# A change to a kernel

A Trainium2 kernel in raw Bass. Each change is traced through the code before it is run; then its result is given, and at the end why.

## The inputs

From the reference program:

~~~python
D_MODEL = 1024
BATCH = 1
SEQ = 256
DEPTH = 1
RET_HEADS = 4
RET_HEAD_DIM = D_MODEL // 2 // RET_HEADS
RET_WIDTH = RET_HEADS * RET_HEAD_DIM
RET_CHUNK = 128
DN_HEADS = 4
DN_HEAD_DIM = D_MODEL // 2 // DN_HEADS
DN_WIDTH = DN_HEADS * DN_HEAD_DIM
DN_CHUNK = 64
CONV_WIDTH = 4
ROPE_THETA = 10000.0
N_GROUPS = 4
EXPERTS_PER_GROUP = 8
N_EXPERTS = N_GROUPS * EXPERTS_PER_GROUP
TOP_K = 2
D_EXPERT = D_MODEL // 2
N_MOD = 6
NORM_EPS = 1e-6
IN_COLS = 4 * RET_WIDTH + 4 * DN_WIDTH + 2 * DN_HEADS
N_MIXERS = 4
EPS = 1e-6
POOL_WINDOWS = (2, 4, 8, 16)
POOL_GROUP = D_MODEL // len(POOL_WINDOWS)
S5_GROUP = 16
S5_GROUPS = D_MODEL // S5_GROUP
S5_STATE = 64
S5_DT_MIN = 1e-3
S5_DT_MAX = 1e-1
LRU_WIDTH = D_MODEL
LRU_BLOCKS = 4
LRU_BLOCK = LRU_WIDTH // LRU_BLOCKS
LRU_CONV = 4
LRU_C = 8.0
SB_HEADS = 16
SB_HEAD_DIM = D_MODEL // SB_HEADS
SB_Q_BLOCK = 128
FFN_HIDDEN = 2816
FFN_CONV = 3
_drawn_inputs = setup_inputs
def setup_inputs(seed=0):
    out = dict(first_inputs(seed))
    for name, value in second_inputs(seed + 1).items():
        if name != "x":
            out[name + "_2"] = value
    return out
def setup_inputs(seed=0):
    import zlib
    import numpy as np
    out = dict(_drawn_inputs(seed))
    spreads = {}
    factors = {'norm1_w': 3.449,
     'dn_norm_w': 4.595,
     'norm2_w': 3.37,
     'b_group': 23.52,
     'b_expert': 4.678,
     'final_norm_w': 102.77,
     'norm_mix_g_2': 74.585,
     'norm_ffn_g_2': 17.694,
     'pool_b_2': 123.33,
     'ffn_conv_b_2': 34.54}
    for name, (base, spread) in spreads.items():
        noise = np.random.default_rng([zlib.crc32(name.encode()), seed]).standard_normal(out[name].shape)
        drawn = base * np.exp(spread * noise) if base else spread * noise
        out[name] = __import__('jax').numpy.asarray(drawn.astype(out[name].dtype))
    for name, factor in factors.items():
        out[name] = (out[name] * factor).astype(out[name].dtype)
    return out
~~~

## The kernel

This version passes the check below. Parts that the changes do not touch are left out, as marked.

~~~python
from contextlib import ExitStack
import numpy as np
import concourse.bass as bass
from concourse import mybir
ALU = mybir.AluOpType
ACT = mybir.ActivationFunctionType
AX = mybir.AxisListType.X
F32 = mybir.dt.float32
F32R = mybir.dt.float32r
I32 = mybir.dt.int32
# ... lines 11 to 16 stand in the diff
MIDDLE = NE // 2
SMALL_LOADS = 12 * 16
WINDOWS = (2, 4, 8, 16)
SECOND = 1
FIRST = (0, 2)
class Tally:
    def __init__(self, sem):
        self.sem, self.n, self.at = sem, 0, {}
    def up(self, *name):
        self.n += 1
        if name:
            self.at[name] = self.n
        return self.sem, 1
    def now(self):
        return self.sem, self.n
    def of(self, *name):
        return self.sem, self.at[name]
class Banks:
    def __init__(self):
        self.turn, self.count, self.kept, self.at = 0, [0] * 8, set(), {}
# ... lines 37 to 41 left out
    def take(self, name, keep):
        while self.turn % 8 in self.kept:
            self.turn += 1
        b = self.turn % 8
        self.turn += 1
        self.count[b] += 1
        self.at[name] = (b, self.count[b])
        if keep:
            self.kept.add(b)
        return b, self.count[b]
class Slots:
    def __init__(self):
        self.count, self.at, self.before, self.inside = {}, {}, {}, {}
    def place(self, name, s, transfers=1):
        self.count[s] = self.count.get(s, 0) + transfers
        self.before[name] = self.inside.get(s)
        self.inside[s] = name
        self.at[name] = (s, self.count[s])
class Route:
    def __init__(self, sem, p, jobs, done, bank_free, banks):
        self.p, self.jobs = p, jobs
        self.mm = done
        self.high_rows, self.low_rows, self.spread_ready = (sem(p + n) for n in ("high_rows", "low_rows", "spread_ready"))
        self.picked, self.silu_done = sem(p + "picked"), sem(p + "silu_done")
        self.bank_free, self.banks = bank_free, banks
    def drained(self, *name):
        b, k = self.banks.at[name]
        return self.bank_free[b], k
# ... lines 70 to 73 left out
def constants():
    p = np.arange(128)
    out = {}
    out["ident"] = np.eye(128)
    out["sel"] = np.repeat((p[:, None] % 32 == 0) * 1.0, 128, axis=1)
    out["nhalf"] = np.full((128, 1), -0.5)
# ... lines 80 to 92 stand in the diff
    for h in range(4):
# ... lines 94 to 106 stand in the diff
    t = np.arange(256)[None, :]
    parts = []
    for w in WINDOWS:
        count = np.minimum(t + 1, w)
        band = np.where((t - s >= 0) & (t - s < w), 1.0 / count, 0.0) - (t == s)
        u = t[:, 128:]
        own = np.where((u - (s + 128) >= 0) & (u - (s + 128) < w), 1.0 / w, 0.0) - (u == s + 128)
        parts += [band, own]
    return np.ascontiguousarray(np.concatenate(parts, axis=1), np.float32)
def layout():
    at, out = 0, {}
# ... lines 118 to 121 left out
def program(nc, I, out):
    where, n_const = layout()
    ctx = ExitStack()
    with ctx:
        def sb(name, shape, dt=F32):
            return ctx.enter_context(nc.sbuf_tensor(name, shape, dt))
        def sem(name):
            return ctx.enter_context(nc.semaphore(name))
        C = sb("consts", [128, 258])
# ... lines 131 to 143 left out
        S = sb("S", [128, 3322])
# ... lines 145 to 148 left out
        def sa(name, shape):
            return room_a.enter_context(nc.sbuf_tensor(name, shape, F32))
        arena = sa("arena", [128, 3, 4096])
        proj = sa("proj", [128, 5, 2, 512])
        with ExitStack() as room_q:
            RQ = room_q.enter_context(nc.sbuf_tensor("RQ", [128, 8, 256], F32))
        RQr = room_a.enter_context(nc.sbuf_tensor("RQ_r", [128, 8, 256], F32R))
# ... lines 156 to 162 stand in the diff
        room_a.close()
        AH, AL = (sb(k, [128, 22, 256], F32R) for k in ("act_h", "act_l"))
        WH, WL = (sb(k, [128, 2, 2048], F32R) for k in ("w_h", "w_l"))
        HH, HL = (sb(k, [128, 8, 256], F32R) for k in ("h_h", "h_l"))
        held = nc.dram_tensor("held", (128, 1024), F32, kind="Internal").ap()
        held_r = nc.dram_tensor("held_r", (128, 1280), F32, kind="Internal").ap()
        PS = [ctx.enter_context(nc.psum_tensor(f"ps{i}", [128, 512], F32)) for i in range(8)]
        def cst(name):
            a, n = where[name]
            return C[:, a:a + n] if a < 258 else CB[:, a - 258:a - 258 + n]
# ... lines 173 to 190 left out
        def mid(ap, n=2):
            return ap.unsqueeze(1).to_broadcast([128, n, ap.shape[1]])
        def v4(ps):
            return ps[:, :].rearrange("p (h i) -> p h i", h=4)
# ... lines 195 to 199 left out
            return ap.to_broadcast([128, *shape])
        def tok(n):
# ... lines 202 to 217 stand in the diff
        VBT = qkv[:, 8:12, :].rearrange("p a b -> p (a b)").rearrange(by_heads, n=2, h=4)
        SQ = MX[:, :, :].rearrange("p n (a t) -> p (n a) t", t=256)
# ... lines 220 to 223 left out
        first_at = where["incl"][0] - 258
        w2_first = [CB[:, first_at:first_at + 1024], CB[:, first_at + 1024:first_at + 2048], gates[:, 1, :],
# ... lines 226 to 279 left out
        rows = hT[:, 5, :]
# ... lines 281 to 298 left out
        sv, both = small(2), small(4).rearrange("p (n q) -> p n q", n=2)
# ... lines 300 to 309 left out
        mm, vd, ad, gd = (Tally(sem(n)) for n in ("matmuls_done", "vector_done", "scalar_done", "gpsimd_done"))
        bank_free = [sem(f"bank_free{b}") for b in range(8)]
        banks = Banks()
        slots = [ring[:, i, :] for i in range(R)] + [arena[:, i, :] for i in range(3)]
        slot_full = [sem(f"slot_full{s}") for s in range(R + 3)]
        half_full = [sem(f"half_full{s}") for s in range(R + 3)]
# ... lines 316 to 326 left out
        def part_views(s):
            kind, i, half = parts[s]
# ... lines 329 to 342 left out
        first_a, first_b, second_in = sem("first_down_a"), sem("first_down_b"), sem("second_down")
# ... lines 344 to 352 left out
        def drained(*name):
            b, k = banks.at[name]
            return bank_free[b], k
        (const_in, stacks_in, mods_in, consts2_in, x_in, early_in, small_in, gains_in,
         stored) = (sem(n) for n in ("const_in", "stacks_in", "mods_in", "consts2_in", "x_in", "early_in", "small_in",
                                     "gains_in", "stored"))
        ada_half = sem("ada_half")
        crep_ready, rows_ready, qk_ready, vn_ready, dn_rows, x1_ready = (
            sem(n) for n in ("crep_ready", "rows_ready", "qk_ready", "vn_ready", "dn_rows", "x1_ready"))
        chosen, places_ready, ffn_rows, split_ready, act_ready = (
            sem(n) for n in ("chosen", "places_ready", "ffn_rows", "split_ready", "act_ready"))
        silu_c, qkv_act, qk_squared, softplus_step, qk_exp, exp_decay, head_sq = (
            sem(n) for n in ("silu_c", "qkv_act", "qk_squared", "softplus_step", "qk_exp", "exp_decay", "head_sq"))
        gate_exp, second_sq, mix_rows, w_high, tap_ready, act_high = (
            sem(n) for n in ("gate_exp", "second_sq", "mix_rows", "w_high", "tap_ready", "act_high"))
        pow_ready, gate_rows, decay_ready, masked_ready, rotated, ret_rows, z_weighted, angles = (
# ... lines 369 to 374 stand in the diff
        split_high, split_low, rows_high, rows_low, mixed_high, gate2_in = (
            sem(n) for n in ("split_high", "split_low", "rows_high", "rows_low", "mixed_high", "gate2_in"))
        first_sq, third_sq, weighted_half, pool_scaled = (sem(n) for n in ("first_sq", "third_sq", "weighted_half", "pool_scaled"))
        main = Route(sem, "", [(e, 0) for e in range(NE)], mm, bank_free, banks)
        more = Route(sem, "more_", [(e, blk) for e in range(NE) for blk in range(1, NBLK)],
                     Tally(sem("more_matmuls_done")), [sem(f"more_bank_free{b}") for b in range(8)], Banks())
        more_full, more_used = [sem(f"more_full{i}") for i in range(3)], {}
        more_vd = Tally(sem("more_vector_done"))
        spilled, restored = sem("spilled"), sem("restored")
        more_places_ready, more_shares_ready = sem("more_places_ready"), sem("more_shares_ready")
        def tensor_program(pe):
            def take(*name, keep=False):
                b, k = banks.take(name, keep)
                if k > 1:
                    pe.wait_ge(bank_free[b], k - 1)
                return PS[b]
            def turn_over(n):
                b = banks.next()
                if banks.count[b]:
                    pe.wait_ge(bank_free[b], banks.count[b])
                for _ in range(n):
                    pe.matmul(PS[b][:, 0:256], ident, C[:, 0:256], start=True, stop=True)
            def four(name, lhs, rhs, keep=False):
                ps = take(*name, keep=keep)
# ... lines 399 to 404 stand in the diff
                    i = pe.transpose(ps[:, h * 128:(h + 1) * 128], src(h), ident)
                i.then_inc(*mm.up(*name))
            def four_chunks(ps, s, n, kind, first=False, final=False):
                half = parts[s][2]
                _, high, low = part_views(s)
                w = (low if kind == 1 else high).rearrange("p (k c) -> p k c", k=4)
                for k in range(4):
                    rows_k = hTr[:, 4 * half + k, tok(n)] if kind == 2 else row_high[half][:, k, tok(n)]
# ... lines 413 to 448 left out
            pe.transpose(ps[:, 0:56], stacks[0:56, 0, :], ident[0:56, 0:56]).then_inc(*mm.up("cols"))
# ... lines 450 to 501 left out
            pe.wait_ge(consts2_in, 16)
            for n in range(2):
                i = pe.matmul(ps[:, 8 * n:8 * n + 8], ab_turned[:, tok(n)], cst("ab_sum"), start=True, stop=True)
            i.then_inc(*mm.up("ab_sum"))
# ... lines 506 to 576 left out
            def queries(n):
                if n == 0:
                    pe.wait_ge(qk_ready, 2)
                four(("att", n), lambda h: qkv[:, 4 + h, tok(n)], lambda h: qkv[:, h, tok(n)])
            for n in range(2):
                four(("bt", n), lambda h: BR[:, n, h, :], lambda h: ident)
            pe.wait_ge(qk_ready, 1)
            for n in range(2):
# ... lines 585 to 601 stand in the diff
                    ada(7)
                elif level == 2:
                    project(3)
                elif level == 3:
                    project(5)
                elif level == 4:
# ... lines 608 to 610 left out
                elif level == 6:
                    project(6)
                for n in range(2):
# ... lines 614 to 622 stand in the diff
                    project(4)
                    ada(4)
                elif level == 3:
                    ada(5)
                elif level == 4:
                    turn_rotated(1)
                    ada(6)
                elif level == 5:
# ... lines 631 to 637 left out
            pe.wait_ge(*drained("xt", 6, 0))
            pe.wait_ge(*drained("xt", 6, 1))
# ... lines 640 to 747 left out
            def places():
# ... lines 749 to 817 left out
        def tensor_experts(pe, E, acc, low, high, aside, before_first, behind_first):
            end = NE if E is main else high
            def take(*name, keep=False):
                b, k = E.banks.take(name, keep)
                if k > 1:
                    pe.wait_ge(E.bank_free[b], k - 1)
                return PS[b]
# ... lines 825 to 836 left out
            def up(i):
                u1, half1, full1 = expert_weights(E, "w1", i)
                u3, half3, full3 = expert_weights(E, "w3", i)
                ps = take("up", i)
                for k in range(8):
                    if k % 4 == 0:
                        pe.wait_ge(*E.drained("pick", i // 2, k // 4))
                        pe.wait_ge(*(half1 if k == 0 else full1))
                    pe.matmul(ps[0:SLOTS, :], XTe[i % 2][:, k, :], u1[:, k, :], start=(k == 0), stop=(k == 7))
                    if k % 4 == 0:
                        pe.wait_ge(*(half3 if k == 0 else full3))
                    t = pe.matmul(ps[64:64 + SLOTS, :], XTe[i % 2][:, k, :], u3[:, k, :], start=(k == 0), stop=(k == 7))
                    if k == 3:
                        t.then_inc(*E.mm.up("up_half", i))
                t.then_inc(*E.mm.up("up", i))
# ... lines 852 to 882 left out
            def combine_last(i):
                pe.wait_ge(*E.drained("down", i))
                for n in range(2):
                    for j in range(2):
                        own = slice(64 * j, 64 * j + 64)
# ... lines 888 to 915 left out
        def tensor_last(pe, take, turn_over):
# ... lines 917 to 992 left out
            for h in range(22, 33):
                wh = WH[:, h % 2, :].rearrange("p (c n) -> p c n", c=2)
                wl = WL[:, h % 2, :].rearrange("p (c n) -> p c n", c=2)
                turns = [(k, a) for k in range(2) for a in range(4)]
# ... lines 997 to 1008 left out
        def vector_program(ve):
            pow_at = [0]
            def full(*name):
                ve.wait_ge(*mm.of(*name))
                return PS[banks.at[name][0]]
            def free(*name):
                return bank_free[banks.at[name][0]], 1
# ... lines 1016 to 1029 left out
            def lower(s):
                src, high, low = part_views(s)
                ve.wait_ge(split_high, s + 1)
                ve.tensor_tensor(low, src, high.bitcast(F32), ALU.subtract).then_inc(split_low, 1)
# ... lines 1034 to 1081 left out
            ve.tensor_copy(ab, full("ab_sum")[:, 0:16].rearrange("p (n h) -> p n h", n=2)).then_inc(*free("ab_sum"))
            ve.wait_ge(*drained("ab_sum"))
            ve.wait_ge(early_in, 48)
            ve.tensor_tensor(z, ab[:, :, 0:4], mid(dtb), ALU.add).then_inc(*vd.up("z"))
# ... lines 1086 to 1094 left out
            ve.scalar_tensor_tensor(gl, z, -1.0, mid(eal), ALU.mult, ALU.mult).then_inc(*vd.up())
# ... lines 1096 to 1108 left out
            ve.wait_ge(exp_decay, 1)
            ve.tensor_tensor(BE, EG, beta, ALU.mult).then_inc(*vd.up())
            for n in range(2):
# ... lines 1112 to 1114 left out
                for h in range(4):
                    i = ve.tensor_scalar(DEC[:, n, h, :], ps[:, h * 128:(h + 1) * 128], GC[:, n, h:h + 1], 0.0,
                                         ALU.subtract, ALU.min)
                i.then_inc(*free("dec", n))
# ... lines 1119 to 1130 stand in the diff
                    ve.wait_ge(*mm.of("rq", 1, 1))
                ve.tensor_tensor(WT[:, h, 0:256], ps[:, 0:256], dec_r[:, h, :], ALU.mult)
                ve.tensor_tensor(WT[:, h, 256:384], ps[:, 256:384], dec_r[:, h, 0:128],
# ... lines 1134 to 1139 stand in the diff
                ve.tensor_reduce(ss[:, 4 * n + 4:4 * n + 8], junk, AX, ALU.add).then_inc(*vd.up("head_sum", turn))
            def head_scale(turn, n, o):
                r4 = rr[:, 4 * n + 4:4 * n + 8]
# ... lines 1143 to 1153 stand in the diff
            queries(0)
            lower(2)
            for level in range(1, 7):
                if level == 1:
# ... lines 1158 to 1172 stand in the diff
                    lower(5)
                elif level == 3:
                    gate_total(4)
                    gate_total(5)
                elif level == 5:
# ... lines 1178 to 1184 left out
            ve.tensor_tensor(UK, v4(ps), DEC[:, 0, :, 127:128].to_broadcast([128, 4, 128]), ALU.mult).then_inc(*free("u0"))
            head_sums(1, 0, mixed(0, 0))
            head_scale(1, 0, OR[0])
            ve.tensor_copy(ST, v4(full("st"))).then_inc(*free("st"))
            lower(8)
            ve.tensor_tensor(VN, v4(full("vn")), heads_bc(BE[:, 1, :]), ALU.mult).then_inc(*free("vn"))
            ve.wait_ge(*drained("vn"))
            ve.tensor_tensor(VN, VBT[:, 1], VN, ALU.subtract).then_inc(vn_ready, 1)
# ... lines 1193 to 1195 left out
            ve.tensor_copy(U1, v4(full("u1"))).then_inc(*free("u1"))
            ve.wait_ge(ret_rows, 2)
            ve.tensor_tensor(OR[1], v4(full("oq")), heads_bc(EG[:, 1, :]), ALU.mult).then_inc(*free("oq"))
# ... lines 1199 to 1201 left out
            ve.tensor_tensor(OR[1], OR[1], v4(ps), ALU.add).then_inc(*free("o1"))
            column_total(4)
            def mixed_low(n, g):
                ps = full("m_turned", n, g)
                ve.wait_ge(mixed_high, 2 * g + n + 1)
                ve.tensor_tensor(hTr[:, 4 * g:4 * g + 4, tok(n)], ps[:, :].rearrange("p (c t) -> p c t", c=4),
                                 row_high[g][:, :, tok(n)].bitcast(F32), ALU.subtract).then_inc(*free("m_turned", n, g))
# ... lines 1209 to 1274 left out
            ve.tensor_tensor(sc_g, sc_g, mid(cst("rev4")), ALU.mult).then_inc(*vd.up())
# ... lines 1276 to 1314 left out
            def places():
# ... lines 1316 to 1318 left out
                    ve.tensor_scalar(Q[i], cst("places"), slot[:, k, n:n + 1], cst("ids")[:, i:i + 1], ALU.is_equal,
                                     ALU.mult).then_inc(places_ready, 1)
# ... lines 1321 to 1323 left out
                ve.tensor_scalar(of_block(row_of, 0), ps[:, 0:NE], SPARE, None, ALU.add).then_inc(*free("places", 0))
# ... lines 1325 to 1331 left out
                    ve.tensor_scalar(Q[i], cst("places"), slot[:, k, n:n + 1], gate[:, k, n:n + 1], ALU.is_equal,
                                     ALU.mult).then_inc(shares_ready, 1)
# ... lines 1334 to 1343 left out
                    ve.tensor_scalar(Q[i], cst("places"), slot[:, k, n:n + 1], cst("ids")[:, i:i + 1], ALU.is_equal,
                                     ALU.mult).then_inc(more_places_ready, 1)
# ... lines 1346 to 1350 left out
                    ve.tensor_scalar(Q[i], cst("places"), slot[:, k, n:n + 1], gate[:, k, n:n + 1], ALU.is_equal,
                                     ALU.mult).then_inc(more_shares_ready, 1)
# ... lines 1353 to 1411 left out
        def vector_experts(ve, E, end, aside, places, gate_values, behind_first, middle):
            def full(*name):
                ve.wait_ge(*E.mm.of(*name))
                return PS[E.banks.at[name][0]]
            def free(*name):
                return E.bank_free[E.banks.at[name][0]], 1
            def up(i):
                ps = full("up", i)
                ve.wait_ge(E.silu_done, i + 1)
                if i > 1:
                    ve.wait_ge(*E.mm.of("turn_h", i - 2))
                ve.tensor_tensor(HD[i % 2], SL[i % 2], ps[64:64 + SLOTS, :], ALU.mult).then_inc(*free("up", i))
# ... lines 1424 to 1438 left out
            def low_part(i):
                for j in range(2):
                    own, other = slice(64 * j, 64 * j + 64), slice(64 - 64 * j, 128 - 64 * j)
# ... lines 1442 to 1592 left out
        def scalar_program(ac):
            def full(*name):
                ac.wait_ge(*mm.of(*name))
                return PS[banks.at[name][0]]
            def free(*name):
                return bank_free[banks.at[name][0]], 1
# ... lines 1599 to 1612 left out
            def ada(j):
# ... lines 1614 to 1625 left out
                else:
                    ac.copy(dst, ps[:, :]).then_inc(*free("ada", j))
# ... lines 1628 to 1634 left out
            for g in range(2):
                for n in range(2):
                    ac.wait_ge(*drained("x_turned", n, g))
                ac.copy(row_high[g], hT[:, 4 * g:4 * g + 4, :]).then_inc(rows_high, 1)
            def higher(s):
                kind, i, _ = parts[s]
                src, high, _ = part_views(s)
                ac.wait_ge(*filled((kind, i)))
                if s > 1:
                    ac.wait_ge(*mm.of("part", s - 2))
                ac.copy(high, src).then_inc(split_high, 1)
# ... lines 1646 to 1656 left out
            ac.wait_ge(*drained("ab_sum"))
# ... lines 1658 to 1675 left out
            ac.activation(EG, GC, ACT.Exp).then_inc(exp_decay, 1)
            higher(1)
            for n in range(2):
                ac.wait_ge(*drained("dec", n))
                ac.activation(DEC[:, n], DEC[:, n], ACT.Exp).then_inc(exp_decay, 1)
# ... lines 1681 to 1689 left out
            def turn_rotated(seg):
                for n in range(2):
                    ps = full("rq", seg, n)
                    ac.copy(RQ[:, 4 * seg:4 * seg + 4, tok(n)], v4(ps)).then_inc(*free("rq", seg, n))
            def head_squares(junk, o):
                ac.activation(junk, o, ACT.Square).then_inc(head_sq, 1)
            def retained(n):
# ... lines 1697 to 1699 left out
                ac.copy(OR[n], v4(ps)).then_inc(*free("ret", n))
# ... lines 1701 to 1708 left out
            ac.copy(KT, v4(full("kt"))).then_inc(*free("kt"))
            for level in range(1, 7):
                for n in range(2):
# ... lines 1712 to 1718 stand in the diff
                    higher(4)
                    project(0, 0)
# ... lines 1721 to 1723 left out
                elif level == 3:
# ... lines 1725 to 1740 left out
            def turn_mixed(n, g):
                ps = full("m_turned", n, g)
                ac.copy(row_high[g][:, :, tok(n)], ps[:, :].rearrange("p (c t) -> p c t", c=4)).then_inc(mixed_high, 1)
# ... lines 1744 to 1753 left out
            ac.copy(OR[0], v4(full("o0"))).then_inc(*free("o0"))
# ... lines 1755 to 1765 left out
            def turned(n):
                ps = full("x1_turned", n, 0)
                ac.copy(hT[:, 0:4, tok(n)], ps[:, :].rearrange("p (c t) -> p c t", c=4)).then_inc(*free("x1_turned", n, 0))
# ... lines 1769 to 1788 left out
            def aside(i):
# ... lines 1790 to 1794 left out
                if i == FIRST_GAIN - 2:
                    ac.wait_ge(gains_in, 64)
                    ac.wait_ge(gains_zeroed, 2)
                    ac.copy(gain_parts[0:4, :], gain_in).then_inc(gains_high, 1)
                q = i - FIRST_GAIN
                if 0 <= q < 8:
                    row = GAINS[q // 2][1]
                    ac.copy(row[:, col_range(q % 2)], full("gain", q)[:, :]).then_inc(*free("gain", q))
# ... lines 1803 to 1821 left out
        def scalar_experts(ac, E, end, aside, middle):
            def up(i):
                ac.wait_ge(*E.mm.of("up", i))
                ps = PS[E.banks.at["up", i][0]]
                if i > 1:
                    ac.wait_ge(*E.drained("up", i - 2))
                ac.activation(SL[i % 2], ps[0:SLOTS, :], ACT.Silu).then_inc(E.silu_done, 1)
            def high(i):
# ... lines 1830 to 1832 left out
                for j in range(2):
                    own = slice(64 * j, 64 * j + 64)
# ... lines 1835 to 1852 left out
        def scalar_last(ac, full, free, row_squares):
# ... lines 1854 to 1863 left out
            def mix(n):
                ac.wait_ge(*vd.of("norms", n))
                ac.wait_ge(second_sq, n + 1)
                ac.activation(MX[:, n, :], V[n], ACT.Copy, scale=both[:, n, 1:2]).then_inc(mix_rows, 1)
            def high(h):
# ... lines 1869 to 1873 left out
                ac.copy(dst, src).then_inc(w_high, 1)
# ... lines 1875 to 1889 left out
            for n in range(2):
                for g in range(2):
                    ps = full("f_turned", n, g)
                    ac.copy(HH[:, 4 * g:4 * g + 4, tok(n)], ps[:, :].rearrange("p (c t) -> p c t", c=4)).then_inc(act_high, 1)
# ... lines 1894 to 1905 left out
            def act_top(h):
                ac.wait_ge(gated, h + 1)
                ac.copy(AH[:, h, :], TH[:, 2 * (h % 4), :]).then_inc(act_high, 1)
# ... lines 1909 to 1926 left out
        def gpsimd_program(po):
            def power(scale, eps_val, src, tmp):
                m, y, _ = tmp
                po.tensor_scalar(m, src, scale, eps_val, ALU.mult, ALU.add).then_inc(*gd.up())
                po.wait_ge(*gd.now())
# ... lines 1932 to 1934 left out
                power(1.0 / 1024, 1e-6, ss[:, n:n + 1], [q[:, 0:1] for q in tms[n]])
            def head_power(turn, n):
# ... lines 1937 to 1942 stand in the diff
                row_power("x_sq", n, n=n)
            po.wait_ge(*vd.of("gates"))
# ... lines 1945 to 1947 left out
            po.wait_ge(*mm.of("dn", 2, 3))
            for g in range(2):
# ... lines 1950 to 1964 stand in the diff
            def rotate(seg, n):
                pv = proj[:, seg, n, :].rearrange("p (h a f) -> p h a f", h=4, a=2)
                x1, x2 = pv[:, :, 0, :], pv[:, :, 1, :]
                cb, sb_ = mid(cs[:, n, :], 4), mid(sn[:, n, :], 4)
# ... lines 1969 to 1973 left out
                for q, (xa, tr) in enumerate(((x1, cb), (x2, sb_), (x2, cb), (x1, sb_))):
                    po.tensor_tensor(rt[q], xa, tr, ALU.mult).then_inc(*gd.up())
                po.wait_ge(*gd.now())
                po.tensor_tensor(x1, rt[0], rt[1], ALU.subtract)
# ... lines 1978 to 1983 left out
            def weight_z(n):
                po.wait_ge(*drained("proj", 4, n))
# ... lines 1986 to 1991 stand in the diff
            PI = 3.1415925
            po.wait_ge(small_in, SMALL_LOADS)
            po.tensor_copy(posf, posi[:, :]).then_inc(*gd.up())
            po.wait_ge(consts2_in, 16)
            po.wait_ge(*gd.now())
            for n in range(2):
                po.tensor_scalar(ang[:, n, :], cst("freq"), posf[:, n:n + 1], None, ALU.mult).then_inc(*gd.up())
            po.wait_ge(*gd.now())
            po.tensor_scalar(kk_, ang, float(1 / (2 * np.pi)), None, ALU.mult).then_inc(*gd.up())
            po.wait_ge(*gd.now())
            po.tensor_scalar(kk_, kk_, MAGIC, None, ALU.add).then_inc(*gd.up())
            po.wait_ge(*gd.now())
            po.tensor_scalar(kk_, kk_, -MAGIC, None, ALU.add).then_inc(*gd.up())
            for cc in (C1, C2, C3):
                po.wait_ge(*gd.now())
                po.tensor_scalar(cs, kk_, -cc, None, ALU.mult).then_inc(*gd.up())
                po.wait_ge(*gd.now())
                po.tensor_tensor(ang, ang, cs, ALU.add).then_inc(*gd.up())
            po.wait_ge(*gd.now())
            po.tensor_scalar(ang, ang, PI, -PI, ALU.min, ALU.max).then_inc(angles, 1)
# ... lines 2012 to 2018 stand in the diff
                    rotate(0, 1)
                elif level == 3:
# ... lines 2021 to 2031 left out
            for j in range(4):
                po.tensor_scalar(rows[:, 64 * j:64 * j + 64], cst("places")[:, 0:64], 64.0 * j, None, ALU.add).then_inc(rows_made, 1)
# ... lines 2034 to 2037 left out
            po.tensor_tensor(gain_sel, ident[64:128, 64:68].unsqueeze(2).to_broadcast([64, 4, 128]),
                             ident[64:128, 96:100].unsqueeze(2).to_broadcast([64, 4, 128]), ALU.add).then_inc(gains_zeroed, 1)
# ... lines 2040 to 2054 left out
        def sync_program(sp):
            def used(name):
                if name == ("high",):
                    return mm.of("wo", 1, 1)
                kind, i = name
# ... lines 2060 to 2068 left out
            def used_half(name):
                kind = name[0]
# ... lines 2071 to 2099 left out
            load_in("dn", 2, 3072)
            sp.wait_ge(ab_zeroed, 1)
# ... lines 2102 to 2108 stand in the diff
            small_load(gates[:, 0, :], I["b_ada"][0, 2048:3072].partition_broadcast(128))
            small_load(WR[:, :, 0:4], I["w_group"][0].rearrange("(p c) n -> p c n", c=8))
            small_load(WR[:, :, 4:36], I["w_expert"][0].rearrange("(p c) n -> p c n", c=8))
            small_load(rb[:, 0:4], I["b_group"][0, :].partition_broadcast(128))
            small_load(rb[:, 4:36], I["b_expert"][0, :].partition_broadcast(128))
            cw2 = I["ffn_conv_w_2"].rearrange("l k (m p) -> (l k m) p", p=128)
            small_load(stacks[0:96, 1, :], cw2[0:96, :])
            small_load(stacks[0:36, 2, :], cw2[96:132, :])
            small_load(stacks[36:80, 2, :], I["ffn_conv_b_2"].rearrange("l (m p) -> (l m) p", p=128))
# ... lines 2118 to 2132 left out
            for i in range(2):
                sp.dma_start(bias2[64 * i:64 * i + 64, :],
                             I["b_ada"][0, 5120 + 512 * i:5632 + 512 * i].partition_broadcast(64)).then_inc(gate2_in, 16)
            load_ada(11)
# ... lines 2137 to 2143 stand in the diff
            def expert(kind, e):
                w, c = chunks[kind]
                return w[e].rearrange("(p c) n -> p c n", c=c)
# ... lines 2147 to 2182 left out
            sp.dma_start(CB[:, first_at:first_at + 2048].rearrange("p (a b) -> p a b", b=1024), w2_src[:, 0:2, :]).then_inc(first_a, 16)
# ... lines 2184 to 2191 left out
            with sp.If(some > 0):
# ... lines 2193 to 2205 left out
                def load_more(s, i):
                    kind = ("w1", "w3", "w2")[s]
                    src = expert(kind, more.jobs[i][0])
                    if i:
                        sp.wait_ge(*more.mm.of("down" if kind == "w2" else "up", i - 1))
# ... lines 2211 to 2230 left out
            sp.dma_start(slots[s][:, 0:1536], I["late"]).then_inc(slot_full[s], 16)
            sp.dma_start(slots[s][:, 2048:4096].rearrange("p (a b) -> p a b", b=256),
                         I["pool_w_2"][0].rearrange("g (c p) d -> p (g c) d", p=128)).then_inc(slot_full[s], 16)
# ... lines 2234 to 2301 left out
~~~

## The check

Each version is built for the chip and then run in the instruction-level simulator with its race detector on. The run must end, and the outputs must be finite and agree with the reference within bounds. A version can fail by a data race, a semaphore race, a deadlock, NaN or inf, wrong values, a read of memory that it has not written, or a refusal by the build. The simulator fills memory that was never written with NaN and refuses most reads of bytes that still belong to an earlier tile.

## Change 1, to the kernel above

~~~diff
--- before.py
+++ after.py
@@ -11,6 +11,7 @@
 U32 = mybir.dt.uint32
 R = 4
 SLOTS = 64
+HALF = 64
 NBLK = 256 // SLOTS
 NE = 32
 SPARE = 9999.0
@@ -80,13 +81,21 @@
     out["eps"] = np.full((128, 1), 1e-6)
     out["strict"] = (p[:, None] < p[None, :]) * 1.0
     out["ones"] = np.ones((128, 128))
+    freq = np.float32(10000.0) ** (-np.arange(0, 128, 2, dtype=np.float32) / np.float32(128))
+    out["freq"] = np.tile(freq[None], (128, 1))
+    out["rev4"] = np.tile(np.arange(4, 0, -1)[None], (128, 1))
+    out["rev8"] = np.tile(np.arange(8, 0, -1)[None], (128, 1))
+    out["places"] = np.tile((np.arange(128) % SLOTS)[None], (128, 1))
+    out["ids"] = np.stack([p, p + 128, p, p + 128], axis=1) - SPARE
+    out["ab_sum"] = (p[:, None] % 32 == np.arange(8)[None, :]) * 1.0
     out["incl"] = (p[:, None] <= p[None, :]) * 1.0
-    masks = []
-    for level in range(7):
+    masks, q, own = [], p[:, None] % HALF, np.arange(HALF)[None, :]
+    for level in range(6):
         b = 1 << level
-        same = (p[:, None] // (2 * b)) == (p[None, :] // (2 * b))
-        masks.append(same & ((p[:, None] // b) % 2 == 0) & ((p[None, :] // b) % 2 == 1))
+        same = (q // (2 * b)) == (own // (2 * b))
+        masks.append(same & ((q // b) % 2 == 0) & ((own // b) % 2 == 1))
     out["masks"] = np.concatenate(masks, axis=1) * 1.0
+    out["ident_half"] = (q == own) * 1.0
     i = np.arange(256)
     rel = (i[None, :] - p[:, None]).astype(np.float64)
     dec = []
@@ -94,13 +103,6 @@
         lg = np.log1p(-(2.0 ** (-5.0 - h)))
         dec.append(np.where(rel >= 0, np.exp(lg * np.maximum(rel, 0)), 0.0) * 128.0 ** -0.5)
     out["decay"] = np.concatenate(dec, axis=1)
-    freq = np.float32(10000.0) ** (-np.arange(0, 128, 2, dtype=np.float32) / np.float32(128))
-    out["freq"] = np.tile(freq[None], (128, 1))
-    out["rev4"] = np.tile(np.arange(4, 0, -1)[None], (128, 1))
-    out["rev8"] = np.tile(np.arange(8, 0, -1)[None], (128, 1))
-    out["places"] = np.tile((np.arange(128) % SLOTS)[None], (128, 1))
-    out["ids"] = np.stack([p, p + 128, p, p + 128], axis=1) - SPARE
-    out["ab_sum"] = (p[:, None] % 32 == np.arange(8)[None, :]) * 1.0
     return {k: np.ascontiguousarray(v, np.float32) for k, v in out.items()}
 def late_constants():
     s = np.arange(128)[:, None]
@@ -156,7 +158,7 @@
         with ExitStack() as room_h:
             hT = room_h.enter_context(nc.sbuf_tensor("hT", [128, 8, 256], F32))
         hTr = room_a.enter_context(nc.sbuf_tensor("hT_r", [128, 8, 256], F32R))
-        CB = sa("consts2", [128, n_const - 258])
+        CB = sa("consts2", [128, where["incl"][0] - 258 + 2048])
         part_ = sa("part", [128, 2, 512])
         stacks = sa("stacks", [128, 3, 128])
         WR = sa("WR", [128, 8, 36])
@@ -202,16 +204,20 @@
             return slice(n * 128, (n + 1) * 128)
         ident, incl, strict, ones = cst("ident"), cst("incl"), cst("strict"), cst("ones")
         eps, sel, half = cst("eps"), cst("sel"), cst("nhalf")
-        masks = cst("masks").rearrange("p (l i) -> p l i", l=7)
+        masks = cst("masks").rearrange("p (l i) -> p l i", l=6)
         dec_r = cst("decay").rearrange("p (h i) -> p h i", h=4)
         pool_ = arena[:, :, :].rearrange("p a b -> p (a b)")
         D9 = [pool_[:, 1024 * i:1024 * i + 1024].rearrange("p (n h i) -> p n h i", n=2, h=4) for i in range(9)]
-        DEC, BT, ATT, AT, PM = D9[0:5]
-        LT, XM, XT = D9[5:7], D9[7], D9[8]
+        DEC, BT, ATT, XT = D9[0], D9[1], D9[2], D9[8]
+        def half_blocks(i):
+            return pool_[:, 512 * i:512 * i + 512].rearrange("p (n h i) -> p n h i", n=2, h=4)
+        AT, ATL, PM, XM, XTD = half_blocks(6), half_blocks(7), half_blocks(8), half_blocks(14), half_blocks(15)
+        LT = [half_blocks(10), half_blocks(11)]
+        TOP, LOW = slice(0, HALF), slice(HALF, 128)
         qkv = pool_[:, 9216:12288].rearrange("p (m t) -> p m t", m=12)
-        U0, UK = PM[:, 0], PM[:, 1]
+        U0, UK = D9[4][:, 0], D9[4][:, 1]
         U1 = UK
-        ST, VN = LT[0][:, 0], LT[0][:, 1]
+        ST, VN = D9[5][:, 0], D9[5][:, 1]
         by_heads = "p (n h i) -> p n h i"
         GR = RQ[:, 0:4, :].rearrange("p a b -> p (a b)").rearrange(by_heads, n=2, h=4)
         BR = RQ[:, 4:8, :].rearrange("p a b -> p (a b)").rearrange(by_heads, n=2, h=4)
@@ -369,6 +375,7 @@
             sem(n) for n in ("pow_ready", "gate_rows", "decay_ready", "masked_ready", "rotated", "ret_rows",
                              "z_weighted", "angles"))
         ab_zeroed, chunk_ready_a, chunk_ready_v = sem("ab_zeroed"), sem("chunk_ready_a"), sem("chunk_ready_v")
+        diagonal_ready = sem("diagonal_ready")
         rows_made, gated, router_scaled, h2_rows = (sem(n) for n in ("rows_made", "gated", "router_scaled", "h2_rows"))
         gains_zeroed, gains_high, gains_low = (sem(n) for n in ("gains_zeroed", "gains_high", "gains_low"))
         overflow_known, shares_ready = sem("overflow_known"), sem("shares_ready")
@@ -399,6 +406,14 @@
                 for h in range(4):
                     i = pe.matmul(ps[:, h * 128:(h + 1) * 128], lhs(h), rhs(h), start=True, stop=True)
                 i.then_inc(*mm.up(*name))
+            def half_pairs(kind, level, lhs, rhs, both=True):
+                ps = [take(kind, level, n) for n in range(2)]
+                turns = [(0, TOP), (1, LOW), (1, TOP), (0, LOW)] if both else [(1, TOP), (0, TOP)]
+                for h in range(4):
+                    for n, rows in turns:
+                        i = pe.matmul(ps[n][rows, HALF * h:HALF * h + HALF], lhs(rows, n, h), rhs(rows, n, h), start=True, stop=True)
+                        if h == 3 and (n, rows) in turns[-2:]:
+                            i.then_inc(*mm.up(kind, level, n))
             def four_turned(name, src, keep=False):
                 ps = take(*name, keep=keep)
                 for h in range(4):
@@ -585,17 +600,26 @@
                 four(("at", n), lambda h: qkv[:, 4 + h, tok(n)], lambda h: qkv[:, 4 + h, tok(n)])
             project(0)
             project(1)
-            for n in range(2):
-                pe.wait_ge(masked_ready, n + 1)
-                four(("l0", n), lambda h: LT[0][:, n, h, :], lambda h: ident)
+            pe.wait_ge(masked_ready, 2)
+            half_pairs("xm", 0, lambda rows, n, h: LT[0][rows, n, h, :], lambda rows, n, h: ident[rows, rows])
             keys_by_token()
             queries(0)
             for level in range(1, 7):
                 L2 = LT[level % 2]
                 for n in range(2):
-                    pe.wait_ge(masked_ready, 2 * level + n + 1)
-                    pe.wait_ge(*(drained("l0", n) if level == 1 else drained("xm", level - 1, n)))
-                    four(("pm", level, n), lambda h: L2[:, n, h, :], lambda h: XM[:, n, h, :])
+                    if level < 6:
+                        pe.wait_ge(masked_ready, 2 * level + n + 1)
+                    else:
+                        pe.wait_ge(*drained("at", n))
+                    pe.wait_ge(*drained("xm", level - 1, n))
+                if level < 6:
+                    half_pairs("pm", level, lambda rows, n, h: L2[rows, n, h, :], lambda rows, n, h: XM[rows, n, h, :])
+                else:
+                    for n in range(2):
+                        ps = take("pm", 6, n)
+                        for h in range(4):
+                            i = pe.matmul(ps[LOW, HALF * h:HALF * h + HALF], ATL[TOP, n, h, :], XM[TOP, n, h, :], start=True, stop=True)
+                        i.then_inc(*mm.up("pm", 6, n))
                 if level == 1:
                     queries(1)
                 elif level == 5:
@@ -614,9 +638,15 @@
                     pe.wait_ge(*drained("pm", level, n))
                     if level > 1:
                         pe.wait_ge(*drained("xt", level - 1, n))
-                    four(("xt", level, n), lambda h: PM[:, n, h, :], lambda h: XT[:, n, h, :])
-                    if level < 6:
-                        four(("xm", level, n), lambda h: XT[:, n, h, :], lambda h: PM[:, n, h, :])
+                if level < 6:
+                    half_pairs("xm", level, lambda rows, n, h: XTD[rows, n, h, :], lambda rows, n, h: PM[rows, n, h, :], both=level < 5)
+                    half_pairs("xt", level, lambda rows, n, h: PM[rows, n, h, :], lambda rows, n, h: XTD[rows, n, h, :])
+                else:
+                    for n in range(2):
+                        ps = take("xt", 6, n)
+                        for h in range(4):
+                            i = pe.matmul(ps[TOP, HALF * h:HALF * h + HALF], PM[LOW, n, h, :], XT[LOW, n, h, LOW], start=True, stop=True)
+                        i.then_inc(*mm.up("xt", 6, n))
                 if level == 1:
                     project(2)
                 elif level == 2:
@@ -1119,12 +1149,16 @@
             lower(1)
             for n in range(2):
                 ps = full("bt", n)
-                ve.wait_ge(decay_ready, n + 1)
+                ve.wait_ge(exp_decay, n + 2)
                 ve.tensor_tensor(BT[:, n], v4(ps), DEC[:, n], ALU.mult).then_inc(*free("bt", n))
             for n in range(2):
                 ps = full("at", n)
                 ve.wait_ge(*drained("bt", n))
-                ve.tensor_tensor(AT[:, n], v4(ps), BT[:, n], ALU.mult).then_inc(*free("at", n))
+                for rows in (TOP, LOW):
+                    ve.tensor_tensor(AT[rows, n], v4(ps)[rows, :, rows], BT[rows, n, :, rows], ALU.mult).then_inc(diagonal_ready, 1)
+            for n in range(2):
+                ve.tensor_tensor(ATL[TOP, n], v4(PS[banks.at["at", n][0]])[TOP, :, LOW], BT[TOP, n, :, LOW],
+                                 ALU.mult).then_inc(*free("at", n))
             def scores(h):
                 ps = full("scores", h)
                 if h == 0:
@@ -1134,6 +1168,7 @@
                                  ALU.mult).then_inc(*free("scores", h))
             def queries(n):
                 ps = full("att", n)
+                ve.wait_ge(decay_ready, n + 1)
                 ve.tensor_tensor(ATT[:, n], v4(ps), DEC[:, n], ALU.mult).then_inc(*free("att", n))
             def head_sums(turn, n, junk):
                 ve.wait_ge(head_sq, turn)
@@ -1143,11 +1178,13 @@
                 newton(r4, [q[:, 4:8] for q in tms[n]])
                 ve.wait_ge(*vd.now())
                 ve.tensor_tensor(o, o, heads_bc(r4), ALU.mult).then_inc(*vd.up("head_scaled", turn))
-            idb = mid(ident, 4)
+            def halves(ps):
+                return ps[:, 0:4 * HALF].rearrange("p (h i) -> p h i", h=4)
+            idb = mid(cst("ident_half"), 4)
             for n in range(2):
                 ve.wait_ge(masked_ready, n + 1)
-                ve.tensor_tensor(XT[:, n], idb, LT[0][:, n], ALU.subtract)
-                ve.tensor_tensor(XM[:, n], idb, v4(full("l0", n)), ALU.subtract).then_inc(*free("l0", n))
+                ve.tensor_tensor(XTD[:, n], idb, LT[0][:, n], ALU.subtract)
+                ve.tensor_tensor(XM[:, n], idb, halves(full("xm", 0, n)), ALU.subtract).then_inc(*free("xm", 0, n))
             full("vb", 1)
             for n in range(2):
                 ve.tensor_tensor(VBT[:, n], v4(full("vb", n)), heads_bc(beta[:, n, :]), ALU.mult).then_inc(*free("vb", n))
@@ -1158,15 +1195,22 @@
                     queries(1)
                 elif level == 2:
                     lower(4)
+                if level < 6:
+                    for n in range(2):
+                        ps, rows = halves(full("xm", level, n)), slice(0, 128) if level < 5 else TOP
+                        ve.wait_ge(*drained("xm", level - 1, n))
+                        ve.tensor_tensor(XM[rows, n], XM[rows, n], ps[rows], ALU.subtract).then_inc(*free("xm", level, n))
                 for n in range(2):
-                    if level < 6:
-                        ps = full("xm", level, n)
-                        ve.wait_ge(*(drained("l0", n) if level == 1 else drained("xm", level - 1, n)))
-                        ve.tensor_tensor(XM[:, n], XM[:, n], v4(ps), ALU.subtract).then_inc(*free("xm", level, n))
-                    ps = full("xt", level, n)
+                    ps = halves(full("xt", level, n))
                     if level > 1:
                         ve.wait_ge(*drained("xt", level - 1, n))
-                    ve.tensor_tensor(XT[:, n], XT[:, n], v4(ps), ALU.subtract).then_inc(*free("xt", level, n))
+                    if level < 5:
+                        ve.tensor_tensor(XTD[:, n], XTD[:, n], ps, ALU.subtract).then_inc(*free("xt", level, n))
+                    elif level == 5:
+                        ve.tensor_tensor(XT[TOP, n, :, TOP], XTD[TOP, n], ps[TOP], ALU.subtract)
+                        ve.tensor_tensor(XT[LOW, n, :, LOW], XTD[LOW, n], ps[LOW], ALU.subtract).then_inc(*free("xt", 5, n))
+                    else:
+                        ve.tensor_scalar(XT[TOP, n, :, LOW], ps[TOP], -1.0, None, ALU.mult).then_inc(*free("xt", 6, n))
                 if level == 1:
                     lower(3)
                 elif level == 2:
@@ -1712,7 +1756,8 @@
                     ps = full("pm", level, n)
                     if level > 1:
                         ac.wait_ge(*drained("xt", level - 1, n))
-                    ac.copy(PM[:, n], v4(ps)).then_inc(*free("pm", level, n))
+                    rows = slice(0, 128) if level < 6 else LOW
+                    ac.copy(PM[rows, n], ps[rows, 0:4 * HALF].rearrange("p (h i) -> p h i", h=4)).then_inc(*free("pm", level, n))
                 if level == 1:
                     rope_tables()
                 elif level == 2:
@@ -1937,6 +1982,9 @@
                 po.wait_ge(*vd.of("head_sum", turn))
                 power(1.0 / 128, 1e-6, ss[:, 4 * n + 4:4 * n + 8], [q[:, 4:8] for q in tms[n]])
             po.memset(AB, 0.0).then_inc(ab_zeroed, 1)
+            po.wait_ge(ab_zeroed, 1)
+            po.memset(XT[LOW, :, :, TOP], 0.0).then_inc(*gd.up())
+            po.wait_ge(*gd.now())
             po.wait_ge(const_in, 16)
             po.tensor_tensor(both_halves, ident[:, 0:36], ident[:, 64:100], ALU.add).then_inc(*gd.up())
             for n in range(2):
@@ -1950,15 +1998,12 @@
                 po.wait_ge(rows_high, g + 1)
                 po.tensor_tensor(hTr[:, 4 * g:4 * g + 4, :], hT[:, 4 * g:4 * g + 4, :], row_high[g].bitcast(F32),
                                  ALU.subtract).then_inc(rows_low, 1)
-            for n in range(2):
-                po.wait_ge(exp_decay, n + 2)
-                po.tensor_tensor(DEC[:, n], DEC[:, n], mid(incl, 4), ALU.mult).then_inc(decay_ready, 1)
             def masked(level):
                 for n in range(2):
                     if level == 0:
-                        po.wait_ge(*drained("at", n))
+                        po.wait_ge(diagonal_ready, 2 * n + 2)
                     elif level == 2:
-                        po.wait_ge(*drained("l0", n))
+                        po.wait_ge(*drained("xm", 0, n))
                     elif level > 2:
                         po.wait_ge(*mm.of("pm", level - 2, n))
                     po.tensor_tensor(LT[level % 2][:, n], AT[:, n], mid(masks[:, level, :], 4), ALU.mult).then_inc(masked_ready, 1)
@@ -1986,6 +2031,8 @@
                 po.tensor_tensor(segment(4, n), segment(4, n), mid(dnw, 4), ALU.mult).then_inc(z_weighted, 1)
             masked(0)
             masked(1)
+            for n in range(2):
+                po.tensor_tensor(DEC[:, n], DEC[:, n], mid(incl, 4), ALU.mult).then_inc(decay_ready, 1)
             MAGIC = 12582912.0
             C1, C2 = 6.28125, 0.0019350051879882812
             C3 = float(2 * np.pi - C1 - C2)
@@ -2012,7 +2059,7 @@
             po.wait_ge(*ad.of("abs"))
             po.tensor_scalar(cs, cs, -1.0, float(np.pi / 2), ALU.mult, ALU.add).then_inc(angles, 1)
             for level in range(1, 7):
-                if level < 6:
+                if level < 5:
                     masked(level + 1)
                 if level == 2:
                     rotate(0, 0)
@@ -2102,7 +2149,7 @@
             sp.dma_start(AB[:, :, 0:8], w_in[:, :, 4096:4104]).then_inc(early_in, 16)
             sp.dma_start(alog, I["a_log"][0, :].partition_broadcast(128)).then_inc(early_in, 16)
             sp.dma_start(dtb, I["dt_bias"][0, :].partition_broadcast(128)).then_inc(early_in, 16)
-            sp.dma_start(CB[:, :], I["consts"][:, 258:n_const]).then_inc(consts2_in, 16)
+            sp.dma_start(CB[:, 0:n_const - 258], I["consts"][:, 258:n_const]).then_inc(consts2_in, 16)
             small_load(dnw, I["dn_norm_w"][0, :].partition_broadcast(128))
             sp.dma_start(posi[:, :], I["positions"].rearrange("b (n p) -> p (b n)", p=128),
                          allow_slow_non_contiguous=True).then_inc(small_in, 16)
@@ -2137,7 +2184,8 @@
             load(("wo", 0), w_out[:, :, 0:512])
             load(("wo", 1), w_out[:, :, 512:1024])
             w2_src = I["w2"][0][0].rearrange("(p c) n -> p c n", c=4)
-            sp.wait_ge(masked_ready, 14)
+            sp.wait_ge(masked_ready, 12)
+            sp.wait_ge(decay_ready, 2)
             sp.wait_ge(*drained("scores", 3))
             sp.dma_start(CB[:, first_at:first_at + 2048].rearrange("p (a b) -> p a b", b=1024), w2_src[:, 0:2, :]).then_inc(first_a, 16)
             chunks = {"w1": (I["w1"][0], 8), "w3": (I["w3"][0], 8), "w2": (I["w2"][0], 4)}
~~~

### Trace

1. The hunks in order.
- `HALF = 64` is added.
- Constants: `freq`..`ab_sum` move before `incl`; `masks` becomes 6 levels of 64 columns; `ident_half` is new.
- `CB` is sized `where["incl"][0] - 258 + 2048`; its load covers `0:n_const - 258`.
- Arena views: `AT, ATL, PM, XM, XTD, LT` become 512-column half blocks; `XT`, `U0/UK`, `ST/VN` keep their bytes.
- New semaphore `diagonal_ready`.
- TensorE: `half_pairs` issues 64×64 matmuls into two banks; `l0` becomes `("xm",0)`; level 6 has its own loops.
- VectorE: `bt` waits on `exp_decay`; `AT`, `ATL` written by halves; `queries` waits on `decay_ready`; `XTD`, `XM`, `XT` updates.
- ScalarE: `PM` copy of 256 columns.
- GpSimd: memset of `XT[LOW,:,:,TOP]`; the `DEC*incl` mask moves after `masked(1)`; `masked` covers levels 0 to 5.
- SyncE: waits `masked_ready` 12 and `decay_ready` 2 before overwriting `CB`.

2. Size of `CB`. From `incl` on: incl 128, masks 384, ident_half 64, decay 1024, total 1600. That is below 2048, so the load fits and the w2 load of `first_at:first_at + 2048` ends exactly at the tensor's end. Before the change that stretch held 128+896+1024 = 2048, followed by 212+ columns that now lie before `incl`; the size is the same as before.

3. Arena columns. AT 3072–3583, ATL 3584–4095 (old D9[3]); PM 4096–4607; LT 5120–6143; XM 7168–7679; XTD 7680–8191; XT 8192–9215; qkv from 9216. No two new views overlap. `U0` shares bytes with `PM` and `ST/VN` with `LT`, used after level 6 behind `drained("xt", 6, n)`.

4. Who else writes the bytes of the new memset? `po.memset(XT[LOW, :, :, TOP], 0.0)` runs at the start of GpSimd, waiting only on `ab_zeroed`. `arena` is `[128, 3, 4096]`, so columns 8192–9215 are the first 1024 columns of `arena[:, 2, :]`, and `slots` includes `arena[:, i, :]` as load targets. If an early load filled that slot from column 0, it would race with the memset and destroy the zeros. An early load that is printed is `load_in("dn", 2, 3072)`; its body and the slot placement are left out, so the printed lines show no such write. The read of these zeros by TensorE after level 6 is ordered through `po.wait_ge(*gd.now())`, then `masked_ready`, which TensorE waits on.

5. `masked_ready` counts. `masked(0)` gives 1, 2; `masked(1)` gives 3, 4; the loop at levels 1 to 4 runs `masked(2..5)`, giving 12. TensorE waits for `2*level+n+1`: 3, 4 at level 1, 7, 8 at level 3, 11, 12 at level 5. SyncE waits for 12. All are reached, and the counter has one producer.

6. The moved `DEC` mask carries no wait of its own. Is it ordered after the exp and after VectorE's read for `BT`? `masked(0)` waits `diagonal_ready` 2 then 4. Those four increments come from `AT` ops that wait `drained("bt", n)`, the increment on the `BT` op that read `DEC[:, n]` after `exp_decay >= n+2`. Both orders close there. The later reader `queries(n)` waits `decay_ready, n + 1`. ScalarE does not touch `DEC` again in the printed lines.

7. Unmasked `DEC` in `BT`: the exponent passes through `ALU.min` with 0.0, so values lie in [0,1] and stay finite. The level masks select only column above row inside a block; `ATL` is `[TOP, LOW]`, wholly above the diagonal. The line that reads `DEC[:, 0, :, 127:128]` sees incl = 1 for every row. The unmasked entries never enter a product.

8. `ATL` reads bank `("at", n)` without `full`, but VectorE already waited on it in the loop above. Its input `BT` is covered by `drained("bt", n)`. The bank is freed on the `ATL` op; the two `AT` reads precede it on VectorE's FIFO queue and GpSimd never touches the bank. TensorE waits `drained("at", n)` at level 6 before reading `ATL`. Each op has one PSUM and one SBUF input, with equal start partitions.

9. `half_pairs` and banks. With `rows` = TOP the tile is (0,0); with LOW it is (64,64), the row from where the operands start and the column from where the output starts, as the tile-position rule asks. One bank receives both row tiles. The Trainium skill, "PSUM — Partial Sum Buffer", says two TensorE writes from different row tiles of one tiling mode collide in one bank × quadrant, and quotes AWS that different row tiles may not use one bank at once. Here TOP writes quadrants 0–1 and LOW quadrants 2–3. The order is b0 TOP, b1 LOW, b1 TOP, b0 LOW, b0 TOP: pairs in one bank are adjacent at the second and third turn, on different quadrants. By the measured bank × quadrant rule this is clean; by the stricter wording it is a risk. Level 6: `pm` is row tile 0 to column 64, `xt` row tile 64 to column 0, one row tile per bank. Every matmul is start and stop, so written-bits do not matter.

10. Increments. `turns[-2:]` is `(1,TOP),(0,LOW)`, the last write of each bank at h = 3; for `both=False` it is `(1,TOP),(0,TOP)`. Slice equality works in the tuple test. n = 1 gets tally k+1, n = 0 gets k+2. The Trainium skill, "TensorE: Matmul & The Clock Gate", states that matmuls finish in program order, so each count covers its bank.

11. Level order. TensorE waits `drained("pm", level, n)` and `drained("xt", level-1, n)` for both n before `xm` and `xt`. At level 1 `XTD` comes from an op with no increment; TensorE has waited `drained("xm", 0, n)`, posted by the next VectorE op, the same pairing as the old `l0` lines. VectorE's overwrite of `XTD` waits `full("xt", level, n)`, later than the `xm` reads. ScalarE's overwrite of `PM` waits `drained("xt", level-1, n)`, which follows both `xm` and `xt` matmuls. `LT` reuse: level 2 waits `drained("xm",0,n)`, later levels `mm.of("pm", level-2, n)`; for level 3, n = 0, that is the last matmul of `pm` 1. At level 6 `drained("xm", 5, n)` exists, and only `XM[TOP]` is read. `ps[rows]` with TOP reads only written partitions.

12. Values. Level 0: `lhsT.T @ ident` transposes each diagonal block, so XM = I − LTᵀ. Level 6: PM[LOW] = ATLᵀ·XM[TOP]; xt = PM[LOW]ᵀ·XT[LOW,LOW]; the old update was 0 − xt in the upper-right block, matching the factor −1. The lower-left block is zero from the memset. `XT[TOP,TOP]` is written before the op that posts `free("xt",5,n)`. All four quarters of `XT` are written.

13. Deadlock? VectorE's `queries(0)` needs `decay_ready` 1, which needs only `diagonal_ready` 4, posted earlier. GpSimd's `masked(2)` needs `("xm",0)` drained, also before `queries(0)`. Taking two banks at once needs earlier users drained; VectorE frees `xm` then `xt` in TensorE's order. No cycle appears in the printed lines.

14. Weighing. No fault is certain. The riskiest accesses are the shared banks in `half_pairs`, closed by disjoint quadrants through `ps[n][rows, ...]`, and the early memset into `arena[:, 2]`, whose competing loads are unseen. The forecast is a pass.

Verdict before the run: it passes the check (chance of passing: 62 in 100).

### Result

The version passed the check. It also gave the right result on a Trainium2 chip.

## Why change 1 passed

A near version failed with a data race:

~~~text
RaceCondition: Serialization hazard (Pool instruction with Q7 core 0 writing SBUF partitions 64-79 then Pool instruction with Q7 core 4 writing SBUF partitions 64-79): the earlier instruction is Pool instruction #6 and engine Pool is only synchronized with Pool instructions through #5 when the current instruction issues; two Q7 cores both reading, or both writing, the same 16 SBUF partitions at the same time can corrupt data and hang the Pool engine (seen on trn2 hardware). Make the Pool engine wait for the earlier instruction's completion before it issues the current one.
Earlier instruction:
[cut]
~~~

From that version to this one:

~~~diff
--- before.py
+++ after.py
@@ -1985,4 +1985,5 @@
             po.wait_ge(ab_zeroed, 1)
             po.memset(XT[LOW, :, :, TOP], 0.0).then_inc(*gd.up())
+            po.wait_ge(*gd.now())
             po.wait_ge(const_in, 16)
             po.tensor_tensor(both_halves, ident[:, 0:36], ident[:, 64:100], ALU.add).then_inc(*gd.up())
~~~

The riskiest new instruction is the GpSimd memset `po.memset(XT[LOW, :, :, TOP], 0.0)`, which starts at partition 64. The near version lacked the `po.wait_ge(*gd.now())` behind it. Its message names a Pool instruction whose Q7 core 0 writes partitions 64-79, followed by one whose core 4 writes the same partitions, with no wait for the first.

The earlier instruction is cut, so the pair is only likely: the memset, then `po.tensor_tensor(both_halves, ...)`, whose output spans all 128 partitions. The `const_in` wait between them counts a load, not the memset.

The deciding rule comes from the message: two Q7 cores must not write the same 16 partitions at once, even at different bytes. The Trainium skill, "GPSIMD Engine Reference", agrees that consecutive Pool instructions are no barrier between cores. On trn2 this has been seen to corrupt data and hang the engine, as the message says; the near version was not run on a chip.

The added wait holds Pool until the memset's `gd` increment arrives; `po.wait_ge(ab_zeroed, 1)` likely guards the front side (not run without it). The old kernel had no such memset.

The other risks close in the code: `diagonal_ready` orders the moved `DEC` mask after the `BT` read, and `masked_ready` reaches 12.

The trace in hindsight. Step 4 quoted `po.wait_ge(*gd.now())` but credited it only with ordering TensorE's later read; the hazard with the next Pool instruction was never examined. Steps 5 and 6 closed the count and `DEC` risks correctly. Step 7's last sentence is too strong as worded: unmasked `DEC` entries do enter the elementwise products for `BT` and `AT`, and the level masks then multiply them by zero, so its conclusion holds.

Step 6, "ScalarE does not touch `DEC` again", stands. Step 9 is incomplete rather than false: bank 0 also takes adjacent LOW then TOP writes across h. Step 2's "212+ columns" recounts to 64+4+8+128+4+8 = 216, so the size claim holds.

Step 4 rested on left-out loads, step 13 on printed lines only. The result settles the arena doubt for the detector; the chip run gave right values with the shared banks, in that run.

To carry over. When a change adds a GpSimd instruction whose output starts at a partition other than 0, check that a wait on a completion semaphore or an explicit drain on Pool stands between it and the Pool instructions before and behind it in which a different Q7 core writes those partitions, even where the bytes differ.
